# A change to a kernel

A Trainium2 kernel in raw Bass. Each change is traced through the code before it is run; then its result is given, and at the end why.

## The inputs

From the reference program:

~~~python
D_MODEL = 1024
BATCH = 1
SEQ = 256
DEPTH = 2
CHUNK = 64
HEAD_DIM = 64
SWA_HEADS = 8
SWA_KV_HEADS = 2
SWA_GROUP = SWA_HEADS // SWA_KV_HEADS
SWA_WINDOW = 128
SWA_WIN_CHUNKS = (SWA_WINDOW + CHUNK - 1) // CHUNK
RWKV_HEADS = 4
RWKV_W_RANK = 64
RWKV_A_RANK = 64
RWKV_G_RANK = 128
RWKV_GN_EPS = 64e-5
FOX_HEADS = 4
FOX_BLOCK = 128
DSA_HEADS = 4
IDX_HEADS = 4
IDX_DIM = 64
DSA_TOPK_MAX = 256
DSA_BLOCK = 128
D_FF = 2816
N_EXPERTS = 8
TOP_K = 2
D_FF_EXPERT = 1408
N_DENSE = (DEPTH + 1) // 2
N_MOE = DEPTH // 2
N_BRANCHES = 4
DN_ALPHA = (2 * DEPTH) ** 0.25
DN_BETA = (8 * DEPTH) ** -0.25
LN_EPS = 1e-5
ATTN_SCALE = HEAD_DIM ** -0.5
IDX_SCALE = IDX_DIM ** -0.5
IDX_W_SCALE = IDX_HEADS ** -0.5
SWA_Q = SWA_HEADS * HEAD_DIM
SWA_KV = SWA_KV_HEADS * HEAD_DIM
RWKV_W = RWKV_HEADS * HEAD_DIM
FOX_W = FOX_HEADS * HEAD_DIM
DSA_W = DSA_HEADS * HEAD_DIM
MIX_WIDTHS = (SWA_Q, RWKV_W, FOX_W, DSA_W)
MIX_WIDTH = SWA_Q + RWKV_W + FOX_W + DSA_W
D_IN = sum(IN_GROUPS)
def setup_inputs(seed=0):
    out = dict(first_inputs(seed))
    for name, value in second_inputs(seed + 1).items():
        if name != "x":
            out[name + "_2"] = value
    return out
def setup_inputs(seed=0):
    import zlib
    import numpy as np
    out = dict(_drawn_inputs(seed))
    spreads = {}
    factors = {'swa_sinks': 8.0,
     'rwkv_w_up': 8.0,
     'rwkv_a0': 7.995,
     'rwkv_k_k': 8.0,
     'rwkv_k_a': 3.975,
     'rwkv_gn_g': 4.98,
     'rwkv_gn_b': 7.933,
     'gate_bias': 3.769,
     'router_b': 4.769,
     'b_mod_2': 2.89,
     'norm_mix_2': 8.0,
     'moba_q_norm_2': 8.0,
     'moba_k_norm_2': 8.0,
     'moba_out_norm_2': 8.0,
     'diff_q_norm_2': 8.0,
     'diff_k_norm_2': 8.0,
     'diff_lambda_2': 4.545,
     'diff_subln_2': 8.0,
     'norm_ffn_2': 7.114}
    for name, (base, spread) in spreads.items():
        noise = np.random.default_rng([zlib.crc32(name.encode()), seed]).standard_normal(out[name].shape)
        drawn = base * np.exp(spread * noise) if base else spread * noise
        out[name] = __import__('jax').numpy.asarray(drawn.astype(out[name].dtype))
    for name, factor in factors.items():
        out[name] = (out[name] * factor).astype(out[name].dtype)
    return out
~~~

## The kernel

This version passes the check below. Parts that the changes do not touch are left out, as marked.

~~~python
from contextlib import ExitStack, contextmanager
import math
import numpy as np
import concourse.bass as bass
from concourse import mybir
F32 = mybir.dt.float32
U32 = mybir.dt.uint32
I32 = mybir.dt.int32
ALU = mybir.AluOpType
ACT = mybir.ActivationFunctionType
AX = mybir.AxisListType.X
P = 128
D = 1024
KT = D // P
SEQ = 256
NT = SEQ // P
DEPTH = 2
HD = 64
CH = 64
NC = SEQ // CH
FF = 1408
FT = FF // P
STEPS = (FT + 1) // 2
# ... lines 24 to 34 left out
SCALE = HD ** -0.5
DECAY = math.exp(-0.5)
NEG = -1e30
TAKEN = -3e38
ROPE_HALF = 8
ROPE_THETA = 500000.0
# ... lines 41 to 46 stand in the diff
         ("lambda", 256)]
class Signals:
# ... lines 49 to 53 left out
    def sem(self, kind):
        if kind not in self.sems:
            self.sems[kind] = self.ctx.enter_context(self.nc.semaphore(kind))
        return self.sems[kind]
    def made(self, kind, *key, by=1):
        self.count[kind] = self.count.get(kind, 0) + by
        self.value[(kind, key)] = (self.count[kind], self.turn is not None)
        return self.sem(kind), by
    def also(self, kind, *key):
        self.value[(kind, key)] = (self.count[kind], self.turn is not None)
    def ready(self, kind, *key, back=0):
        value, looped = self.known.value[(kind, key)] if self.known else (1, False)
        if looped:
            step, n = self.known.per_turn[kind]
            if self.turn is not None:
                return self.sem(kind), self.turn * step + (value - back * step)
            return self.sem(kind), value + (n - 1) * step
        return self.sem(kind), value
    @contextmanager
    def turns(self, eng, n):
        before = dict(self.count)
# ... lines 75 to 78 left out
        for kind, c in self.count.items():
# ... lines 80 to 83 left out
def build(nc, a, out, known):
    with ExitStack() as ctx:
        S = Signals(nc, ctx, known)
        made, ready = S.made, S.ready
        def sb(name, shape, dt=F32):
            return ctx.enter_context(nc.sbuf_tensor(name, shape, dt))
# ... lines 90 to 92 left out
        oT = sb("oT", [P, 10, SEQ])
# ... lines 94 to 96 left out
        sinks = sb("sinks", [P, DEPTH, 8])
# ... lines 98 to 100 left out
        cond = sb("cond", [P, KT])
# ... lines 102 to 108 stand in the diff
        eye = sb("eye", [P, CH])
# ... lines 110 to 112 left out
        small = sb("small", [P, 256])
        ARENA = 27700
        arena = sb("arena", [P, ARENA])
        psum = ctx.enter_context(nc.psum_tensor("psum", [P, 8, 512], F32))
        top = [0]
        def view(*shape, parts=P, at=None):
            n = int(np.prod(shape))
            o = top[0] if at is None else at
            if at is None:
                top[0] += n
            assert o + n <= ARENA, (o, n)
            v = arena[0:parts, o:o + n]
            names = "abcd"[:len(shape)]
            if len(shape) > 1:
                v = v.rearrange("p (%s) -> p %s" % (" ".join(names), " ".join(names)),
                                **{k: s for k, s in zip(names, shape)})
            return v
# ... lines 130 to 154 left out
        assert top[0] <= gate_at, top[0]
# ... lines 156 to 166 stand in the diff
        mergedT = view(KT, SEQ)
# ... lines 168 to 176 left out
        idxf = small[:, 80:96].rearrange("p (t e) -> p t e", t=NT)
# ... lines 178 to 209 stand in the diff
            return ready("act" if i in (0, 1, 3, 5, 7, 9, 10) else "dve", "in", l, i)
# ... lines 211 to 224 left out
        def kview(w):
            return w.rearrange("(k p) c -> p k c", p=P)
        def hb(h):
            return slice(HD * (h % 2), HD * (h % 2) + HD)
        units1 = ([IN_SWA + UNIT * i for i in range(3)] + [IN_RWKV + UNIT * i for i in range(4)]
                  + [IN_FOX + UNIT * i for i in range(3)] + [IN_DSA, None, IN_DSA + 384])
        def unit_list(segment):
# ... lines 232 to 247 left out
            elif kind in ("out", "out2"):
# ... lines 249 to 258 stand in the diff
                    yield ("in2", l, i), [(0, 256, w[:, :, UNIT * i:UNIT * i + 256])]
        def ffn_units(name, w1, w3, w2):
            for s in range(STEPS):
                n = min(2, FT - 2 * s)
                yield (name, "w1", s), [(0, n * P, kview(w1)[:, :, s * 256:s * 256 + n * P])]
                yield (name, "w3", s), [(0, n * P, kview(w3)[:, :, s * 256:s * 256 + n * P])]
                yield (name, "w2", s), [(None, D, kview(w2)[:, 2 * s:2 * s + n, :])]
        segments = []
# ... lines 267 to 273 stand in the diff
                        a["ffn_w2"][0][p * FF:(p + 1) * FF, :]]
            if seg == "ffn2":
                return [a["w_gate_2"][l][:, p * FF:(p + 1) * FF], a["w_up_2"][l][:, p * FF:(p + 1) * FF],
                        a["w_down_2"][l][p * FF:(p + 1) * FF, :]]
            return [a["exp_w1"][0, p], a["exp_w3"][0, p], a["exp_w2"][0, p]]
# ... lines 279 to 284 left out
        def barrier_of(eng):
            n = [0]
            def come():
                n[0] += 1
                eng.drain()
                eng.sem_inc(S.sem("phase_over"), 1)
                eng.wait_ge(S.sem("phase_over"), 4 * n[0])
# ... lines 292 to 296 left out
        def _(sp):
            take = slot_of()
            order = []
            def load(unit, parts, back=0):
                slot = take()
                if len(order) >= SLOTS:
                    old, old_back = order[-SLOTS]
                    sp.wait_ge(*ready("pe_job", "unit", *old, back=max(old_back, 0)))
                for c0, n, src in parts:
# ... lines 306 to 308 left out
                    else:
                        dst = ring[:, slot, :].rearrange("p (k c) -> p k c", k=KT)[:, :, c0:c0 + n]
# ... lines 311 to 329 stand in the diff
            sp.wait_ge(*ready("dve", "x", "end"))
            sp.dma_start(out[0].rearrange("(t p) d -> p t d", p=P), x[:]).then_inc(S.sem("stored"), 16)
            sp.wait_ge(S.sem("stored"), 16)
        @block.gpsimd
        def _(pool):
            barrier = barrier_of(pool)
            def step(ins):
                ins.then_inc(*made("pool"))
                pool.wait_ge(S.sem("pool"), S.count["pool"])
            def fill_where(t, pattern, cm, base, fill, op=ALU.not_equal):
                step(pool.affine_select(out=t, in_=t, compare_op=op, fill=fill, base=base,
# ... lines 341 to 346 stand in the diff
            for i in range(2):
# ... lines 348 to 363 left out
            for i in range(ROPE_HALF):
# ... lines 365 to 381 stand in the diff
            def step(ins, *key):
                ins.then_inc(*made("act", *key))
# ... lines 384 to 393 left out
            with nc.allow_non_contiguous_dma(reason="small parameters, one column per 128 channels"):
# ... lines 395 to 410 left out
                dma(cond[:], a["c_2"].rearrange("o (k p) -> p (o k)", p=P))
# ... lines 412 to 417 stand in the diff
                    act.wait_ge(*ready("pe_job", "xt", *tag, j))
# ... lines 419 to 421 left out
            def ffn_piece(name, l, p, key, back):
                for s in range(STEPS):
                    n = 256 * min(2, FT - 2 * s)
                    act.wait_ge(*ready("pe_job", "h1", *key, s))
                    if not (p == 0 and s < 2):
                        act.wait_ge(*ready("dve", "g", *(key if s >= 2 else back[0]), (s - 2) % STEPS,
# ... lines 428 to 438 left out
            def gates(l, n, banks):
                for _ in range(n):
                    j = gates_done[0] % 16
                    gates_done[0] += 1
                    cp, b = gate_place(j)
                    act.wait_ge(*ready("pe_job", "gate", l, j))
                    for i in range(2):
                        c = 2 * cp + i
                        step(act.activation(zb[:, b, c, :], psum[:, banks[j % len(banks)], i * 256:i * 256 + 256],
                                            ACT.Identity, bias=prm(l, "gate_b", b * KT + c)), "zb", l, j)
            gates_done = [0]
            def norm_roots(*key):
# ... lines 451 to 483 stand in the diff
# ... lines 484 to 493 left out
                for ct in range(2):
                    step(act.activation(sw[:, ct, :], psum[:, 0, ct * 256:ct * 256 + 256], ACT.Sigmoid,
                                        bias=prm(l, "w0", ct)), "sw", l)
                act.wait_ge(*ready("pe_job", "a_up", l))
                for ct in range(2):
                    step(act.activation(av[:, ct, :], psum[:, 1, ct * 256:ct * 256 + 256], ACT.Sigmoid,
                                        bias=prm(l, "a0", ct)), "a", l)
# ... lines 501 to 504 left out
                step(act.activation(sq[:], psum[:, 3, :].rearrange("p (a b) -> p a b", a=2), ACT.Sqrt,
                                    bias=eps[:, 3:4]), "kk_norm", l)
# ... lines 507 to 563 left out
# ... lines 564 to 570 stand in the diff
# ... lines 571 to 575 left out
                act.dma_start(gains[:, off:off + 256], a["diff_lambda_2"][l].rearrange("i d -> (i d)")
                              .rearrange("(o d) -> o d", o=1).broadcast_to([P, 256])).then_inc(*made("gains", l, by=16))
# ... lines 578 to 584 left out
                for i in range(12):
                    act.wait_ge(*ready("pe_job", "in2", l, i))
                    bank = psum[:, i % 4, :].rearrange("p (t b) -> p t b", t=2)
# ... lines 588 to 619 left out
        def _(pe):
# ... lines 621 to 623 left out
            def job(ins, *key):
                ins.then_inc(*made("pe_job", *key))
            def unit(*key):
                slot = take()
                pe.wait_ge(*ready("slot%d" % slot, "unit", *key))
                return ring[:, slot, :]
            def used(*key):
                S.also("pe_job", "unit", *key)
# ... lines 632 to 677 left out
            def ffn_piece(key, p, back):
                w2 = None
                for s in range(STEPS):
                    n = min(2, FT - 2 * s)
                    for i, (w, what, eng) in enumerate((("w1", "silu", "act"), ("w3", "g", "dve"))):
# ... lines 683 to 685 left out
                        elif p > 0:
                            pe.wait_ge(*ready(eng, what, *back[0], s + STEPS - 2, back=back[1]))
# ... lines 688 to 706 left out
            def out_rows(kind, l, src):
                for k2 in range(4):
                    w = unit(kind, l, k2)
                    for i in range(2):
                        k = 2 * k2 + i
                        for t in range(NT):
                            for h in range(2):
                                ins = pe.matmul(psum[:, 4 + 2 * t + h, :], src[:, k, t * P:t * P + P],
                                                w[:, i * D + h * 512:i * D + h * 512 + 512],
                                                start=(k == 0), stop=(k == KT - 1))
# ... lines 717 to 737 stand in the diff
                    return swa_q[:, hp, :], swa_k[:, hp // 2, :]
                if kind == "fox":
                    return fox_q[:, hp, :], fox_k[:, hp, :]
                if kind == "dsa":
                    return dsa_q[:, hp, :], dsa_k
                if kind == "moba":
                    return qT[:, hp, :], qT[:, 4 + hp, :]
                return qT[:, 8 + hp, :], qT[:, 12 + hp, :]
            def v_of(kind, hp, h, k):
                hd = 2 * hp + h
                if kind == "swa":
                    g = hp // 2
                    return swa_v[:, k, g * HD:g * HD + HD]
                if kind == "fox":
                    return fox_v[:, k, hd * HD:hd * HD + HD]
                if kind == "dsa":
                    return dsa_v[:, k, :]
                if kind == "moba":
# ... lines 756 to 802 stand in the diff
# ... lines 803 to 809 left out
            for l in range(DEPTH):
                turn(x, ("b1", l), None)
                for i in range(13):
                    b = in_bank(i)
                    if i >= 4 and i < 8:
                        pe.wait_ge(*ready("act", "xt", "b1", l, i - 4))
                    elif i >= 8:
                        pe.wait_ge(*in_copied(ready, l, i - 8))
                    if i == 0:
                        pe.wait_ge(*ready("act", "xt", "b1", l, 3))
# ... lines 820 to 1010 left out
# ... lines 1011 to 1034 stand in the diff
                barrier()
# ... lines 1036 to 1059 left out
        def _(dve):
            barrier = barrier_of(dve)
            def step(ins, *key):
                ins.then_inc(*made("dve", *key))
                dve.wait_ge(*here("dve"))
# ... lines 1065 to 1069 left out
            def free(ins, *key):
                ins.then_inc(*made("dve", *key))
            def two(v):
                return v.rearrange("p (a b) -> p a b", a=2)
# ... lines 1074 to 1087 left out
            def ffn_piece(key, p, back, last):
                for s in range(STEPS):
                    n = 256 * min(2, FT - 2 * s)
                    dve.wait_ge(*ready("act", "silu", *key, s))
# ... lines 1092 to 1096 left out
                dve.wait_ge(*ready("pe_job", "down", *key, STEPS - 1))
            def ffn(seg, l):
# ... lines 1099 to 1114 left out
                else:
                    for p in range(2):
                        key = (seg, l, p)
                        ffn_piece(key, p, None, p == 1)
                        for t in range(NT):
                            for h in range(2):
                                xs = x[:, t, h * 512:h * 512 + 512]
                                ys = psum[:, 4 + 2 * t + h, :]
                                if seg == "ffn1":
                                    step(dve.tensor_tensor(xs, ys, xs, ALU.add), "acc", *key)
                                else:
                                    gs = ys_tmp[:, t, h * 512:h * 512 + 512]
# ... lines 1127 to 1182 stand in the diff
                    b = in_bank(i)
                    dve.wait_ge(*ready("pe_job", "in", l, i))
                    bank = psum[:, b, :]
# ... lines 1186 to 1287 left out
                low = slice(0, 4)
                step(dve.tensor_scalar(fox_t[low, 0, :], fox_f[:, 0, :], fbias[:, l:l + 1], None, ALU.add))
# ... lines 1290 to 1309 stand in the diff
                            dst = score if h2 + h == 0 else part
                            step(dve.tensor_scalar(dst[:, 0:nk],
                                                   psum[:, 4 + 2 * qt + h, h2 * 256:h2 * 256 + nk], 0.0,
                                                   dsa_wi[:, qt, 2 * h2 + h:2 * h2 + h + 1], ALU.max, ALU.mult),
# ... lines 1314 to 1327 stand in the diff
                    dve.wait_ge(*ready("act", "sig", l, c))
# ... lines 1329 to 1368 left out
            for dst, quarter in ((1, 0.0), (2, 0.25)):
# ... lines 1370 to 1384 left out
                step(dve.tensor_tensor(ang[:, dst, :], ang[:, dst, :], rope[:, 1, 0:16], ALU.add))
# ... lines 1386 to 1393 stand in the diff
                    step(dve.tensor_reduce(ss16[:, t:t + 1], tok_scaled[:, t, :], AX, ALU.add), "ms", which, l)
# ... lines 1395 to 1407 left out
            for l in range(DEPTH):
# ... lines 1409 to 1411 left out
                for i in range(2):
                    step(dve.tensor_tensor(lp[:, 2 * i, :], lp[:, 2 * i, :], lp[:, 2 * i + 1, :], ALU.mult))
                    step(dve.tensor_reduce(lam[:, i:i + 1], lp[:, 2 * i, :], AX, ALU.add), "lam_sums", l)
# ... lines 1415 to 1421 stand in the diff
                                           par[:, l, b0:b0 + 16], ALU.add))
# ... lines 1423 to 1478 left out
                dve.wait_ge(*ready("pe_job", "out2", l, 3))
# ... lines 1480 to 1490 left out
                    S.also("dve", "x", "end")
# ... lines 1492 to 1503 stand in the diff
# ... lines 1504 to 1516 left out
def kernel(**inputs):
# ... lines 1518 to 1520 left out
    _, known = program(arrays, None, bacc)
    nc, _ = program(arrays, known, bacc)
    r = run(nc, [arrays], core_ids=[0])
    return r.results[0]["out_0"]
~~~

## The check

Each version is built for the chip and then run in the instruction-level simulator with its race detector on. The run must end, and the outputs must be finite and agree with the reference within bounds. A version can fail by a data race, a semaphore race, a deadlock, NaN or inf, wrong values, a read of memory that it has not written, or a refusal by the build. The simulator fills memory that was never written with NaN and refuses most reads of bytes that still belong to an earlier tile.

## Change 1, to the kernel above

~~~diff
--- before.py
+++ after.py
@@ -41,6 +41,9 @@
 SLOTS = 6
 SLOT = 2048
 UNIT = 256
+PACK = 3 * P
+KEYS = [(0, P), (P, SEQ)]
+MOD_UNITS = 6 * D // UNIT
 PARAMS = [("mu", 8), ("w0", 2), ("a0", 2), ("k_k", 2), ("k_a", 2), ("r_k", 2), ("gn_g", 2), ("gn_b", 2),
           ("gate_b", 32), ("norm_mix", 8), ("norm_ffn", 8), ("b_mod", 48)]
 GAINS = [("moba_q", 64), ("moba_k", 64), ("diff_q", 64), ("diff_k", 64), ("moba_out", 64), ("diff_sub", 128),
@@ -102,7 +105,8 @@
         pos = sb("pos", [P, NT], I32)
         ident = sb("ident", [P, P])
         block_ones = sb("block_ones", [P, P])
-        mask = sb("mask", [P, 3, NT, SEQ])
+        mask = sb("mask", [P, 3, PACK])
+        ones = sb("ones", [P, P])
         tri = sb("tri", [P, 2, CH])
         level = sb("level", [P, 6, CH])
         level0 = sb("level0", [P, CH])
@@ -156,11 +160,10 @@
         zb = view(4, KT, SEQ, at=gate_at)
         top[0] = branch_end
         fox_t = view(4, SEQ)
-        select = view(2, 4, SEQ)
         score, picked, part = view(SEQ), view(NT, SEQ), view(SEQ)
-        dsa_bias = view(NT, SEQ)
-        Sm = view(3, 2, SEQ)
-        PT = view(2, 2, NT, P)
+        dsa_bias = view(PACK)
+        Sm = view(4, 2, PACK)
+        PT = view(2, 2, PACK)
         top[0] = 0
         wb = view(10, D)
         prod = view(2, 2, 512)
@@ -178,32 +181,34 @@
         wts = small[:, 96:100].rearrange("p (t e) -> p t e", t=NT)
         e2, turn_no = small[:, 100:102], small[:, 102:103]
         comb, picks = small[:, 104:106], small[:, 106:110].rearrange("p (t e) -> p t e", t=NT)
-        mx, nm, den, es, rc = [small[:, 112 + 6 * i:118 + 6 * i].rearrange("p (b h) -> p b h", b=3)
+        mx, nm, den, es, rc = [small[:, 208 + 8 * i:216 + 8 * i].rearrange("p (b q h) -> p b q h", b=2, q=NT)
                                for i in range(5)]
         m8 = small[:, 144:152]
         ss16, rt16, ri16 = [small[:, 152 + 16 * i:168 + 16 * i] for i in range(3)]
         lam = small[:, 200:208]
         top[0] = 3000
         gains = view(sum(n for _, n in GAINS))
+        grow = view(2, D)
         vtm = view(NT, D)
         qT = view(16, SEQ)
         tq, tsq = view(2, 512), view(2, 512)
         rope = view(6, NT * 4 * ROPE_HALF)
         om = view(NT, D)
-        grow = view(2, D)
-        condb = view(KT, P)
         modT, Amod = view(32), view(2, KT)
         cosb, sinb = view(NT, ROPE_HALF), view(NT, ROPE_HALF)
         ang = view(4, NT * ROPE_HALF)
         angi = ang[:, 3, :].bitcast(I32)
-        Sm2, PT2 = view(3, 2, SEQ), view(2, 2, NT, P)
+        Sm2, PT2 = view(4, 2, PACK), view(2, 2, PACK)
         tok_scaled = view(NT, D)
+        mod_at = ARENA - 3 * SLOT - MOD_UNITS * UNIT
+        modw = view(3, SLOT, at=mod_at)
+        pmod = view(MOD_UNITS, UNIT, at=mod_at + 3 * SLOT)
         ys_tmp = tok_scaled
         oT8 = oT[:, 0:8, :]
         def units_of(seg):
             return UNITS1 if seg == "b1" else UNITS2
-        def pt_bank(seg, i):
-            return 4 if seg == "b1" else 4 + i % 2
+        def o_bank(seg, i):
+            return 6 if seg == "b1" else 6 + i % 2
         def in_bank(i):
             return (4 + i) % 8
         def in_copied(ready, l, i):
@@ -249,10 +254,6 @@
                 w = kview(a["w_out" if kind == "out" else "w_out_2"][l])
                 for k in range(4):
                     yield (kind, l, k), [(None, D, w[:, 2 * k:2 * k + 2, :])]
-            elif kind == "mod":
-                w = kview(a["w_mod_2"][l])
-                for i in range(24):
-                    yield ("mod", l, i), [(0, 256, w[:, :, UNIT * i:UNIT * i + 256])]
             elif kind == "in2":
                 w = kview(a["w_in_2"][l])
                 for i in range(12):
@@ -267,7 +268,7 @@
         for l in range(DEPTH):
             segments += [("in", l), ("gate", l), ("out", l), ("ffn1", l) if l == 0 else ("moe", l)]
         for l in range(DEPTH):
-            segments += [("mod", l), ("in2", l), ("out2", l), ("ffn2", l)]
+            segments += [("in2", l), ("out2", l), ("ffn2", l)]
         def piece_weights(seg, l, p):
             if seg == "ffn1":
                 return [a["ffn_w1"][0][:, p * FF:(p + 1) * FF], a["ffn_w3"][0][:, p * FF:(p + 1) * FF],
@@ -311,19 +312,33 @@
                     inc = made("slot%d" % slot, "unit", *unit, by=16)
                     sp.dma_start(dst, src).then_inc(*inc)
                 order.append((unit, 0))
+            def load_mod(l, first, j):
+                sp.wait_ge(*mod_free(l, first, j))
+                c = (first + j) * UNIT
+                sp.dma_start(modw[:, j % 3, :].rearrange("p (k c) -> p k c", k=KT),
+                             kview(a["w_mod_2"][l])[:, :, bass.ds(c, UNIT)]).then_inc(S.sem("modw%d" % (j % 3)), 16)
+            def mod_free(l, first, j):
+                return S.sem("mod_used"), MOD_UNITS * l + first + j + 1
             for seg, l in segments:
                 if seg in ("ffn1", "ffn2"):
                     for p in range(2):
-                        for unit, parts in ffn_units((seg, l, p), *piece_weights(seg, l, p)):
+                        for n, (unit, parts) in enumerate(ffn_units((seg, l, p), *piece_weights(seg, l, p))):
                             load(unit, parts)
+                            if (seg, l) == ("ffn2", 0) and n % 3 == 2:
+                                if p == 0 and n == 2:
+                                    sp.wait_ge(*ready("act", "silu", "ffn2", 0, 0, 0))
+                                for j in range(2):
+                                    load_mod(1, 0, (p * STEPS + n // 3) * 2 + j)
                 elif seg == "moe":
                     sp.wait_ge(*ready("pe_job", "unit", *order[-1][0]))
                     with S.turns(sp, N_EXP) as e:
                         here = list(ffn_units(("moe", l), a["exp_w1"][0, e], a["exp_w3"][0, e], a["exp_w2"][0, e]))
                         del order[:]
                         order.extend([(unit, 1) for unit, _ in here[-SLOTS:]])
-                        for unit, parts in here:
+                        for n, (unit, parts) in enumerate(here):
                             load(unit, parts)
+                            if n % 6 == 5:
+                                load_mod(0, e * 3, n // 6)
                 else:
                     for unit, parts in unit_list((seg, l)):
                         load(unit, parts)
@@ -341,6 +356,7 @@
                                         pattern=pattern, channel_multiplier=cm))
             for t in (ident, block_ones, eye, level, level0):
                 step(pool.memset(t[:], 0.0))
+            step(pool.memset(ones[:], 1.0))
             step(pool.memset(chunk_gate[:], 1.0))
             step(pool.memset(chunk_gate[:, 0:SEQ:CH], 0.0))
             fill_where(ident[:], [[-1, P]], 1, 0, 1.0)
@@ -365,17 +381,35 @@
                 inv = np.float32(ROPE_THETA) ** (-np.float32(2 * i) / np.float32(2 * ROPE_HALF))
                 step(pool.memset(invf[:, i:i + 1], float(np.float32(inv))))
             step(pool.memset(mask[:], NEG))
-            step(pool.memset(mask[:, 1, :, :], 0.0))
+            step(pool.memset(mask[:, 1, :], 0.0))
             for kind in (0, 2):
                 for t in range(NT):
                     for half in range(2):
                         c = 2 * t + half
                         lo = max(0, c - 2) * CH if kind == 0 else 0
-                        step(pool.memset(mask[HD * half:HD * half + HD, kind, t, lo:(c + 1) * CH], 0.0))
+                        k0 = KEYS[t][0]
+                        step(pool.memset(mask[HD * half:HD * half + HD, kind, k0 + lo:k0 + (c + 1) * CH], 0.0))
             for t in range(NT):
-                fill_where(mask[:, 1, t, :], [[-1, SEQ]], 1, P * t, NEG, ALU.is_ge)
-            for _ in range(N_BARRIERS):
-                barrier()
+                k0, nk = KEYS[t]
+                fill_where(mask[:, 1, k0:k0 + nk], [[-1, nk]], 1, P * t, NEG, ALU.is_ge)
+            def modulation(l):
+                for j in range(MOD_UNITS):
+                    pool.wait_ge(S.sem("modw%d" % (j % 3)), 16 * (MOD_UNITS // 3 * l + j // 3 + 1))
+                    w = modw[:, j % 3, :]
+                    step(pool.tensor_tensor(w.rearrange("p (k c) -> p k c", k=KT),
+                                            w.rearrange("p (k c) -> p k c", k=KT),
+                                            cond[:].unsqueeze(2).broadcast_to([P, KT, UNIT]), ALU.mult))
+                    step(pool.tensor_tensor(w[:, 0:1024], w[:, 0:1024], w[:, 1024:2048], ALU.add))
+                    step(pool.tensor_tensor(w[:, 0:512], w[:, 0:512], w[:, 512:1024], ALU.add))
+                    pool.tensor_tensor(pmod[:, j, :], w[:, 0:256], w[:, 256:512], ALU.add)\
+                        .then_inc(S.sem("mod_used"), 1)
+            pool.sem_inc(S.sem("mod_used"), 3)
+            for b in range(N_BARRIERS):
+                barrier()
+                if b == 2 * 6 - 1:
+                    modulation(0)
+                if b == 3 * 6 - 1:
+                    modulation(1)
         @block.scalar
         def _(act):
             barrier = barrier_of(act)
@@ -412,6 +446,7 @@
                 dma(pos[:], a["positions_2"].rearrange("o (t p) -> p (o t)", p=P))
             act.wait_ge(S.sem("param"), S.count["param"])
             act.wait_ge(S.sem("x_in"), 16)
+            step(act.activation(cond[:], cond[:], ACT.Silu), "cond")
             barrier()
             def transposed(tag):
                 for j in range(4):
@@ -451,33 +486,28 @@
                 act.wait_ge(*ready("dve", "var", *key))
                 step(act.activation(sd, mv[:, :, 1], ACT.Sqrt, bias=eps[:, 0:1]), "sd", *key)
             def attention(l, units, Sb, PTb, seg):
-                for i, u in enumerate(units):
-                    nk = P * (u[2] + 1)
-                    b = i % 3
+                n = len(units)
+                for i in range(n + 2):
+                    if i < n:
+                        u, b = units[i], i % 2
+                        act.wait_ge(*ready("dve", "nm", seg, l, u))
+                        for qt, (k0, nk) in enumerate(KEYS):
+                            for h in range(2):
+                                s = Sb[:, i % 4, h, k0:k0 + nk]
+                                step(act.activation(s, s, ACT.Exp, bias=nm[:, b, qt, h:h + 1],
+                                                    accum_out=den[:, b, qt, h:h + 1]), "exp", seg, l, u)
+                        if u[0] == "swa":
+                            step(act.activation(es[:, b], es[:, b], ACT.Exp), "exp", seg, l, u)
                     if seg == "b1" and i in G[7]:
-                        gates(l, 1, (5,))
-                    act.wait_ge(*ready("dve", "nm", seg, l, u))
-                    for h in range(2):
-                        step(act.activation(Sb[:, b, h, 0:nk], Sb[:, b, h, 0:nk], ACT.Exp,
-                                            bias=nm[:, b, h:h + 1], accum_out=den[:, b, h:h + 1]),
-                             "exp", seg, l, u)
-                    if u[0] == "swa":
-                        for h in range(2):
-                            hd = 2 * u[1] + h
-                            step(act.activation(es[:, b, h:h + 1], sinks[:, l, hd:hd + 1], ACT.Exp,
-                                                bias=nm[:, b, h:h + 1]), "exp", seg, l, u)
-                    if i >= 1:
-                        v = units[i - 1]
-                        turned(v, l, seg, i - 1, PTb)
-                turned(units[-1], l, seg, len(units) - 1, PTb)
+                        gates(l, 1, (7,))
+                    if i >= 2:
+                        turned(units[i - 2], l, seg, i - 2, PTb)
             def turned(v, l, seg, i, PTb):
                 act.wait_ge(*ready("pe_job", "pt", seg, l, v))
                 if i >= 2:
                     act.wait_ge(*ready("pe_job", "o", seg, l, units_of(seg)[i - 2]))
                 nh = 1 if v[0] == "diff" else 2
-                n = v[2] + 1
-                bank = psum[:, pt_bank(seg, i), 0:nh * NT * P].rearrange("p (h k q) -> p h k q", h=nh, k=NT)
-                step(act.copy(PTb[:, i % 2, 0:nh, 0:n, :], bank[:, :, 0:n, :]), "pt", seg, l, v)
+                step(act.copy(PTb[:, i % 2, 0:nh, :], psum[:, 4:4 + nh, 0:PACK]), "pt", seg, l, v)
             for l in range(DEPTH):
                 load_rows(l, a["ln_g"][l, 0], a["ln_b"][l, 0], "ln1", l)
                 transposed(("b1", l))
@@ -564,7 +594,6 @@
             act.wait_ge(*ready("dve", "angles"))
             step(act.activation(sinb[:].rearrange("p a b -> p (a b)"), ang[:, 1, :], ACT.Sin), "rope")
             step(act.activation(cosb[:].rearrange("p a b -> p (a b)"), ang[:, 2, :], ACT.Sin), "rope")
-            step(act.activation(cond[:], cond[:], ACT.Silu), "cond")
             for l in range(DEPTH):
                 off = 0
                 for name, key in (("moba_q_norm_2", 64), ("moba_k_norm_2", 64), ("diff_q_norm_2", 64),
@@ -717,21 +746,22 @@
                     job(ins, kind, l, k2)
                     used(kind, l, k2)
             def scores(l, seg, i, u):
-                kind, hp, qt = u
-                nk = P * (qt + 1)
+                kind, hp = u
                 if i >= 2:
                     pe.wait_ge(*ready("dve", "sm", seg, l, units_of(seg)[i - 2]))
+                q, k = qk_of(kind, hp)
                 for h in range(2):
                     hd = 2 * hp + h
-                    q, k = qk_of(kind, hp)
-                    dst = psum[:, 2 * (i % 2) + h, 0:nk]
-                    ins = pe.matmul(dst, q[hb(h), qt * P:qt * P + P], k[hb(h), 0:nk],
-                                    start=True, stop=(kind != "fox"))
-                    if kind == "fox":
-                        four = slice(HD * h, HD * h + 4)
-                        pe.matmul(dst, select[four, 1, hd, 0:P], fox_t[four, 3, 0:nk], start=False, stop=False)
-                        ins = pe.matmul(dst, fox_t[four, 3, qt * P:qt * P + P], select[four, 0, hd, 0:nk],
-                                        start=False, stop=True)
+                    four = slice(HD * h, HD * h + 4)
+                    head = ident[four, HD * h + hd:HD * h + hd + 1]
+                    for qt, (k0, nk) in enumerate(KEYS):
+                        dst = psum[:, 2 * (i % 2) + h, k0:k0 + nk]
+                        ins = pe.matmul(dst, q[hb(h), qt * P:qt * P + P], k[hb(h), 0:nk],
+                                        start=True, stop=(kind != "fox"))
+                        if kind == "fox":
+                            pe.matmul(dst, head.broadcast_to([4, P]), fox_t[four, 1, 0:nk], start=False, stop=False)
+                            ins = pe.matmul(dst, fox_t[four, 0, qt * P:qt * P + P], head.broadcast_to([4, nk]),
+                                            start=False, stop=True)
                 job(ins, "s", seg, l, u)
             def qk_of(kind, hp):
                 if kind == "swa":
@@ -756,47 +786,48 @@
                     return vtm[:, k, hd * HD:hd * HD + HD]
                 return vtm[:, k, 512 + hp * P:512 + hp * P + P]
             def turn_probs(l, seg, i, u, Sb):
-                kind, hp, qt = u
+                kind, hp = u
                 pe.wait_ge(*ready("dve", "p", seg, l, u))
+                if i >= 1:
+                    pe.wait_ge(*ready("act", "pt", seg, l, units_of(seg)[i - 1]))
+                for h in range(1 if kind == "diff" else 2):
+                    for o in range(0, PACK, P):
+                        ins = pe.transpose(psum[:, 4 + h, o:o + P], Sb[:, i % 4, h, o:o + P], ident[:])
+                job(ins, "pt", seg, l, u)
+            def weigh(l, seg, i, u, PTb):
+                kind, hp = u
+                pe.wait_ge(*ready("act", "pt", seg, l, u))
                 lag = 1 if seg == "b1" else 2
                 if i >= lag:
-                    pe.wait_ge(*ready("act", "pt", seg, l, units_of(seg)[i - lag]))
-                for h in range(1 if kind == "diff" else 2):
-                    for k in range(qt + 1):
-                        o = (h * NT + k) * P
-                        ins = pe.transpose(psum[:, pt_bank(seg, i), o:o + P], Sb[:, i % 3, h, k * P:k * P + P], ident[:])
-                job(ins, "pt", seg, l, u)
-            def weigh(l, seg, i, u, PTb):
-                kind, hp, qt = u
-                pe.wait_ge(*ready("act", "pt", seg, l, u))
-                if i >= 2:
-                    pe.wait_ge(*ready("dve", "o", seg, l, units_of(seg)[i - 2]))
-                b = 6 + i % 2
-                for h in range(1 if kind == "diff" else 2):
-                    for k in range(qt + 1):
-                        probs = PTb[:, i % 2, h, k, :]
-                        if seg == "b1":
-                            ins = pe.matmul(psum[hb(h), b, 0:P], v_of(kind, hp, h, k), probs,
-                                            start=(k == 0), stop=(k == qt))
-                        else:
-                            n = P if kind == "diff" else HD
-                            ins = pe.matmul(psum[:, b, h * HD:h * HD + n], probs, v_of(kind, hp, h, k),
-                                            start=(k == 0), stop=(k == qt))
+                    pe.wait_ge(*ready("dve", "o", seg, l, units_of(seg)[i - lag]))
+                b = o_bank(seg, i)
+                for qt, (k0, nk) in enumerate(KEYS):
+                    for h in range(1 if kind == "diff" else 2):
+                        for k in range(qt + 1):
+                            probs = PTb[:, i % 2, h, k0 + k * P:k0 + k * P + P]
+                            if seg == "b1":
+                                ins = pe.matmul(psum[hb(h), b, qt * P:qt * P + P], v_of(kind, hp, h, k), probs,
+                                                start=(k == 0), stop=(k == qt))
+                            else:
+                                n = P if kind == "diff" else HD
+                                o = qt * P + h * HD
+                                ins = pe.matmul(psum[:, b, o:o + n], probs, v_of(kind, hp, h, k),
+                                                start=(k == 0), stop=(k == qt))
                 job(ins, "o", seg, l, u)
             def attention(l, seg, Sb, PTb):
                 units = units_of(seg)
                 n = len(units)
-                for i in range(n + 2):
-                    if seg == "b1" and i in G[7]:
-                        gates(l, 1, (5,))
+                for i in range(n + 3):
                     if i < n:
-                        if units[i] == ("fox", 0, 0):
+                        if units[i] == ("fox", 0):
                             pe.wait_ge(*ready("dve", "fox_c", l))
                         scores(l, seg, i, units[i])
-                    if 1 <= i < n + 1:
-                        turn_probs(l, seg, i - 1, units[i - 1], Sb)
-                    if i >= 2:
-                        weigh(l, seg, i - 2, units[i - 2], PTb)
+                    if seg == "b1" and i in G[7]:
+                        gates(l, 1, (7,))
+                    if 2 <= i < n + 2:
+                        turn_probs(l, seg, i - 2, units[i - 2], Sb)
+                    if i >= 3:
+                        weigh(l, seg, i - 3, units[i - 3], PTb)
             def turn_qk(l, i):
                 n = QK.index(i)
                 pe.wait_ge(*ready("dve", "roped", l, i))
@@ -1011,24 +1042,18 @@
                 ffn("ffn1" if l == 0 else "moe", l)
                 barrier()
             for l in range(DEPTH):
-                pe.wait_ge(*ready("dve", "condb"))
-                for i in range(24):
-                    w = unit("mod", l, i)
-                    part_, j = divmod(i, 4)
+                for j in range(MOD_UNITS):
+                    part_, q = divmod(j, 4)
                     if part_ in (2, 5):
-                        b = 1 + 2 * (part_ // 3) + j // 2
-                        for k in range(KT):
-                            ins = pe.matmul(psum[:, b, (j % 2) * 256:(j % 2) * 256 + 256], condb[:, k, :],
-                                            w[:, k * 256:k * 256 + 256], start=(k == 0), stop=(k == KT - 1))
+                        b = 1 + 2 * (part_ // 3) + q // 2
+                        ins = pe.matmul(psum[:, b, (q % 2) * 256:(q % 2) * 256 + 256], ones[:], pmod[:, j, :],
+                                        start=True, stop=True)
                     else:
-                        col = {0: 0, 1: 8, 3: 16, 4: 24}[part_] + 2 * j
+                        col = {0: 0, 1: 8, 3: 16, 4: 24}[part_] + 2 * q
                         for s in range(2):
-                            for k in range(KT):
-                                ins = pe.matmul(psum[:, 0, col + s:col + s + 1],
-                                                w[:, k * 256 + s * P:k * 256 + s * P + P], cond[:, k:k + 1],
-                                                start=(k == 0), stop=(k == KT - 1))
-                    job(ins, "mod", l, i)
-                    used("mod", l, i)
+                            ins = pe.matmul(psum[:, 0, col + s:col + s + 1], pmod[:, j, s * P:s * P + P],
+                                            ones[:, 0:1], start=True, stop=True)
+                job(ins, "mod", l)
                 barrier()
                 pe.wait_ge(*ready("dve", "xs", "mix", l))
                 turn(tok_scaled, ("mix", l), None)
@@ -1127,56 +1152,61 @@
                                     step(dve.tensor_tensor(gs, ys, grow[:, 1, h * 512:h * 512 + 512], ALU.mult))
                                     step(dve.tensor_tensor(xs, gs, xs, ALU.add), "acc", *key)
             def scores_in(l, seg, i, u, Sb):
-                kind, hp, qt = u
-                nk, b = P * (qt + 1), i % 3
+                kind, hp = u
+                b = i % 2
                 dve.wait_ge(*ready("pe_job", "s", seg, l, u))
-                if i >= 3:
-                    dve.wait_ge(*ready("pe_job", "pt", seg, l, units_of(seg)[i - 3]))
-                m = dsa_bias[:, qt, :] if kind == "dsa" else mask[:, 0 if kind == "swa" else 1, qt, :]
-                s = Sb[:, b, :, 0:nk]
-                step(dve.scalar_tensor_tensor(out=s, in0=psum[:, 2 * (i % 2):2 * (i % 2) + 2, 0:nk], scalar=SCALE,
-                                              in1=m[:, 0:nk].unsqueeze(1).broadcast_to([P, 2, nk]),
+                if i >= 4:
+                    dve.wait_ge(*ready("pe_job", "pt", seg, l, units_of(seg)[i - 4]))
+                m = dsa_bias if kind == "dsa" else mask[:, 0 if kind == "swa" else 1, :]
+                s = Sb[:, i % 4]
+                step(dve.scalar_tensor_tensor(out=s, in0=psum[:, 2 * b:2 * b + 2, 0:PACK], scalar=SCALE,
+                                              in1=m.unsqueeze(1).broadcast_to([P, 2, PACK]),
                                               op0=ALU.mult, op1=ALU.add), "sm", seg, l, u)
-                step(dve.tensor_reduce(mx[:, b, :], s, AX, ALU.max))
+                for qt, (k0, nk) in enumerate(KEYS):
+                    step(dve.tensor_reduce(mx[:, b, qt, :], s[:, :, k0:k0 + nk], AX, ALU.max))
                 if kind == "swa":
-                    step(dve.tensor_tensor(mx[:, b, :], mx[:, b, :], sinks[:, l, 2 * hp:2 * hp + 2], ALU.max))
-                step(dve.tensor_scalar(nm[:, b, :], mx[:, b, :], -1.0, None, ALU.mult), "nm", seg, l, u)
+                    sink = sinks[:, l, 2 * hp:2 * hp + 2].unsqueeze(1).broadcast_to([P, NT, 2])
+                    step(dve.tensor_tensor(mx[:, b], mx[:, b], sink, ALU.max))
+                    step(dve.tensor_tensor(es[:, b], sink, mx[:, b], ALU.subtract))
+                step(dve.tensor_scalar(nm[:, b], mx[:, b], -1.0, None, ALU.mult), "nm", seg, l, u)
             def probs(l, seg, i, u, Sb):
-                kind, hp, qt = u
-                nk, b = P * (qt + 1), i % 3
+                kind, hp = u
+                b = i % 2
                 dve.wait_ge(*ready("act", "exp", seg, l, u))
                 if kind == "swa":
-                    step(dve.tensor_tensor(den[:, b, :], den[:, b, :], es[:, b, :], ALU.add))
-                step(dve.reciprocal(rc[:, b, :], den[:, b, :]))
-                s = Sb[:, b, :, 0:nk]
+                    step(dve.tensor_tensor(den[:, b], den[:, b], es[:, b], ALU.add))
+                step(dve.reciprocal(rc[:, b], den[:, b]))
                 if kind == "diff":
-                    step(dve.tensor_scalar(rc[:, b, 1:2], rc[:, b, 1:2], lam[:, 5:6], None, ALU.mult))
-                    step(dve.tensor_scalar(s[:, 1, :], s[:, 1, :], rc[:, b, 1:2], None, ALU.mult))
-                    step(dve.scalar_tensor_tensor(out=s[:, 0, :], in0=s[:, 0, :], scalar=rc[:, b, 0:1],
-                                                  in1=s[:, 1, :], op0=ALU.mult, op1=ALU.add), "p", seg, l, u)
-                else:
-                    step(dve.tensor_tensor(s, s, rc[:, b, :].unsqueeze(2).broadcast_to([P, 2, nk]), ALU.mult),
-                         "p", seg, l, u)
+                    step(dve.tensor_scalar(rc[:, b, :, 1], rc[:, b, :, 1], lam[:, 5:6], None, ALU.mult))
+                for qt, (k0, nk) in enumerate(KEYS):
+                    s = Sb[:, i % 4, :, k0:k0 + nk]
+                    if kind == "diff":
+                        step(dve.tensor_scalar(s[:, 1, :], s[:, 1, :], rc[:, b, qt, 1:2], None, ALU.mult))
+                        step(dve.scalar_tensor_tensor(out=s[:, 0, :], in0=s[:, 0, :], scalar=rc[:, b, qt, 0:1],
+                                                      in1=s[:, 1, :], op0=ALU.mult, op1=ALU.add), "p", seg, l, u)
+                    else:
+                        free(dve.tensor_tensor(s, s, rc[:, b, qt, :].unsqueeze(2).broadcast_to([P, 2, nk]),
+                                               ALU.mult), "p", seg, l, u)
             def outs(l, seg, i, u):
-                kind, hp, qt = u
+                kind, hp = u
                 dve.wait_ge(*ready("pe_job", "o", seg, l, u))
-                bank = psum[:, 6 + i % 2, 0:P]
+                bank = psum[:, o_bank(seg, i), 0:SEQ]
                 if seg == "b1":
                     tile = {"swa": 0, "fox": 6, "dsa": 8}[kind] + hp
-                    free(dve.tensor_copy(oT[:, tile, qt * P:qt * P + P], bank), "o", seg, l, u)
+                    free(dve.tensor_copy(oT[:, tile, :], bank), "o", seg, l, u)
                 else:
                     c0 = (0 if kind == "moba" else 512) + hp * P
-                    step(dve.tensor_copy(om[:, qt, c0:c0 + P], bank), "o", seg, l, u)
+                    step(dve.tensor_copy(om[:, :, c0:c0 + P], two(bank)), "o", seg, l, u)
             def attention(l, seg, Sb):
                 units = units_of(seg)
                 n = len(units)
-                for i in range(n + 3):
+                for i in range(n + 4):
                     if i < n:
                         scores_in(l, seg, i, units[i], Sb)
+                    if i >= 4:
+                        outs(l, seg, i - 4, units[i - 4])
                     if 1 <= i < n + 1:
                         probs(l, seg, i - 1, units[i - 1], Sb)
-                    if i >= 3:
-                        outs(l, seg, i - 3, units[i - 3])
             for l in range(DEPTH):
                 step(dve.memset(raw[:, :, 0:1], 0.0))
                 for i in (2, 4, 6, 8, 11, 12, 13):
@@ -1290,20 +1320,15 @@
                 step(dve.tensor_scalar(fox_t[low, 2, :], fox_t[low, 0, :], -1.0, None, ALU.mult))
                 step(dve.tensor_tensor(fox_t[low, 1, :], fox_t[low, 0, :], fox_t[low, 2, :], ALU.max), "fox_abs", l)
                 step(dve.tensor_scalar(fox_t[low, 0, :], fox_t[low, 0, :], 0.0, None, ALU.min))
-                for h in range(4):
-                    for i, val in enumerate((1.0 / SCALE, -1.0 / SCALE)):
-                        for p0 in (0, HD):
-                            step(dve.tensor_scalar(select[p0:p0 + 4, i, h, :],
-                                                   ident[p0:p0 + 4, p0 + h:p0 + h + 1].broadcast_to([4, SEQ]), val,
-                                                   None, ALU.mult))
                 dve.wait_ge(*ready("act", "fox_ln", l))
                 step(dve.tensor_tensor(fox_t[low, 0, :], fox_t[low, 0, :], fox_t[low, 1, :], ALU.subtract))
                 step(dve.memset(fox_t[low, 2, :], 1.0))
                 step(dve.tensor_tensor_scan(fox_t[low, 3, :], fox_t[low, 2, :], fox_t[low, 0, :], 0.0, ALU.mult,
                                             ALU.add))
-                step(dve.tensor_copy(fox_t[HD:HD + 4, 3, :], fox_t[low, 3, :]), "fox_c", l)
-                for qt in range(NT):
-                    nk = P * (qt + 1)
+                for i, val in enumerate((1.0 / SCALE, -1.0 / SCALE)):
+                    for four in (low, slice(HD, HD + 4)):
+                        step(dve.tensor_scalar(fox_t[four, i, :], fox_t[low, 3, :], val, None, ALU.mult), "fox_c", l)
+                for qt, (k0, nk) in enumerate(KEYS):
                     dve.wait_ge(*ready("pe_job", "idx", l, qt))
                     for h2 in range(2):
                         for h in range(2):
@@ -1314,14 +1339,14 @@
                                  "pick", l, qt)
                             if h2 + h:
                                 step(dve.tensor_tensor(score[:, 0:nk], score[:, 0:nk], part[:, 0:nk], ALU.add))
-                    step(dve.tensor_tensor(score[:, 0:nk], score[:, 0:nk], mask[:, 2, qt, 0:nk], ALU.add))
+                    step(dve.tensor_tensor(score[:, 0:nk], score[:, 0:nk], mask[:, 2, k0:k0 + nk], ALU.add))
                     src = score[:, 0:nk]
                     for rnd in range(TOPK // 8):
                         step(dve.max(m8, src))
                         step(dve.match_replace(picked[:, rnd % 2, 0:nk], m8, src, TAKEN))
                         src = picked[:, rnd % 2, 0:nk]
                     step(dve.tensor_tensor(part[:, 0:nk], src, score[:, 0:nk], ALU.is_equal))
-                    step(dve.tensor_scalar(dsa_bias[:, qt, 0:nk], part[:, 0:nk], NEG, None, ALU.mult))
+                    step(dve.tensor_scalar(dsa_bias[:, k0:k0 + nk], part[:, 0:nk], NEG, None, ALU.mult))
                 attention(l, "b1", Sm)
                 barrier()
                 for c in range(KT):
@@ -1386,8 +1411,6 @@
                 step(dve.tensor_scalar(rope[:, 1, 0:16], ang[:, dst, :], -math.pi, 2 * math.pi, ALU.is_lt, ALU.mult))
                 step(dve.tensor_tensor(ang[:, dst, :], ang[:, dst, :], rope[:, 1, 0:16], ALU.add))
                 step(dve.tensor_scalar(ang[:, dst, :], ang[:, dst, :], PI_IN, -PI_IN, ALU.min, ALU.max), "angles")
-            dve.wait_ge(*ready("act", "cond"))
-            step(dve.tensor_copy(condb[:], cond[:].unsqueeze(2).broadcast_to([P, KT, P])), "condb")
             def rms_rows(which, l):
                 for t in range(NT):
                     step(dve.tensor_tensor(tok_scaled[:, t, :], x[:, t, :], x[:, t, :], ALU.mult))
@@ -1415,7 +1438,7 @@
                 dve.wait_ge(*ready("act", "lam", l))
                 step(dve.tensor_tensor(lam[:, 4:5], lam[:, 3:4], lam[:, 2:3], ALU.subtract))
                 step(dve.tensor_scalar(lam[:, 5:6], lam[:, 4:5], -lam_init, None, ALU.add))
-                dve.wait_ge(*ready("pe_job", "mod", l, 23))
+                dve.wait_ge(*ready("pe_job", "mod", l))
                 for seg_, c0 in ((0, 0), (1, 24)):
                     b0 = poff["b_mod"][0] + c0
                     step(dve.tensor_tensor(modT[:, 16 * seg_:16 * seg_ + 16], psum[:, 0, 16 * seg_:16 * seg_ + 16],
@@ -1492,12 +1515,9 @@
                 barrier()
         return S
 QK = [0, 1, 2, 3, 6, 7, 8, 9]
-UNITS1 = ([("swa", hp, qt) for hp in range(4) for qt in range(NT)]
-          + [("fox", hp, qt) for hp in range(2) for qt in range(NT)]
-          + [("dsa", hp, qt) for hp in range(2) for qt in range(NT)])
-UNITS2 = ([("moba", hp, qt) for hp in range(4) for qt in range(NT)]
-          + [("diff", hp, qt) for hp in range(4) for qt in range(NT)])
-G = [2, 1, 1, 2, (1, 1, 1, 1, 0), (1, 1, 0, 0), 1, (4, 8, 12)]
+UNITS1 = [("swa", hp) for hp in range(4)] + [("fox", hp) for hp in range(2)] + [("dsa", hp) for hp in range(2)]
+UNITS2 = [("moba", hp) for hp in range(4)] + [("diff", hp) for hp in range(4)]
+G = [2, 1, 1, 2, (1, 1, 1, 1, 0), (1, 1, 0, 0), 2, (3, 6)]
 assert G[0] + G[1] + G[2] + G[3] + sum(G[4]) + sum(G[5]) + G[6] + len(G[7]) == 16
 N_BARRIERS = 1 + DEPTH * 6 + DEPTH * 6
 _INS = ["x", "w_in", "swa_sinks", "rwkv_mu", "rwkv_w0", "rwkv_w_up", "rwkv_a0", "rwkv_a_up", "rwkv_g_up",
~~~

### Trace

1. Diff in order.
 - Constants: `PACK`=384, `KEYS`=[(0,128),(128,256)], `MOD_UNITS`=24. `mask` becomes [P,3,384]; `ones` is new.
 - Branch-1 arena: `select` removed, `dsa_bias`, `Sm`, `PT` resized; softmax statistics move to `small[208:248]`.
 - Branch-2 arena: `grow` moved up, `condb` removed, `Sm2`/`PT2` larger, `modw` and `pmod` at fixed places near the top. `o_bank` replaces `pt_bank`.
 - SP: "mod" ring units removed; `load_mod` with semaphores `modw0..2` and `mod_used`.
 - Pool: packed masks, `modulation(0)` after barrier b=11, `modulation(1)` after b=17. ACT: SiLU of `cond` moved before the first barrier; attention restaggered.
 - PE: both query tiles per unit, fox operands from `ident`, modulation from `pmod`. DVE: packed softmax, fox rows, `condb` removed. Units become 8 per branch; `G` changes.

2. Are packed masks right? For t=1, k0=128, nk=256: the causal fill has `base` 128 over 256 keys, at columns 128..383. Window fills write `k0+lo : k0+(c+1)*CH`; c=3 gives 192..383. `dsa_bias[:, k0:k0+nk]` covers 0..127 and 128..383. All 384 columns are written before the packed read.

3. Is the fox term unchanged? Row i=0 gets c/SCALE and i=1 gets -c/SCALE on partitions 0..3 and 64..67. `ident[four, HD*h+hd]` selects row hd. Multiplying by `fox_t[four,1]` gives -c_k/SCALE, and by `fox_t[four,0]` gives c_q/SCALE, as `select` did. PE waits "fox_c", whose last record covers all four writes. The three matmuls of one qt finish their group before the next `start=True` in that bank, and the Trainium skill's PSUM page says `first_mm` clears bits but not data.

4. Pipeline rotation: PE at trip i does scores(i), turn(i-2), weigh(i-3); ACT exp(i), turned(i-2); DVE scores_in(i), outs(i-4), probs(i-1).
 - i=0: s(0), nm(0), exp(0).
 - i=4: `Sb[0]` is reused after "pt"(0), issued at PE trip 2. `nm[0]` was last consumed by exp(2), which probs(2) waits for, and `den[0]` by probs(2), already run at DVE trip 3.
 - Branch 1 weigh(3) at PE trip 6 waits "o"(2), from DVE trip 6, after scores_in(6), whose s(6) PE has already issued. No cycle.
 - Last: n=8, PE trip 10 weighs 7, DVE trip 11 copies 7, ACT trip 9 turns 7.
 Banks: scores 0-3, transposes 4-5, output 6, gate 7. The gate at PE trip 3 follows "sm"(1), hence after the indexer's reads of bank 7. `G` sums 2+1+1+2+4+2+2+2=16. PE's gate body is left out. The two `free` multiplies write disjoint columns, and "p" records the later one.

5. Branch 1 space: 1024+1024+384+3072+1536=7040 floats against the former 7168. No growth into what follows.

6. Semaphore counts for modulation. `pool.sem_inc(mod_used, 3)`; load j of layer 0 waits for j+1. j=0,1,2 pass on 3; j=3 needs 4, so one finished unit, freeing slot 0. Layer 1, j=3: 28=3+24+1. Pool waits `modw0` for 16*(8l+j//3+1). The mixture loop yields 3 loads per expert times 8 = 24. Each DMA to a slot follows the previous consumer, so no two in-flight DMAs share a semaphore. SP never waits before barrier 12 for Pool's progress, since the first expert's three loads pass. No hang here.

7. Where do `modw` and `pmod` lie? From `top[0] = 3000`: gains 704 to 3704; grow to 5752; vtm to 7800; qT to 11896; tq and tsq to 13944; rope 384 to 14328; om to 16376; modT and Amod to 16424; cosb and sinb to 16456; ang to 16520; Sm2 3072 to 19592; PT2 1536 to 21128; tok_scaled 21128..23176. `mod_at`=27700-6144-6144=15412. Slot 0 is 15412..17460, slot 1 to 19508, slot 2 19508..21556; `pmod` 21556..27700. The end fits exactly in ARENA, so the `view` assert passes. But slot 0 covers cosb/sinb, and slot 2 plus `pmod[0..6]` cover `tok_scaled`, which is also `ys_tmp`.

8. Does anyone touch `ys_tmp` during `modulation(1)`? Six barriers per layer follow the first, so b=17 is the fifth of second-part layer 0 and Pool works during its ffn2. SP loads those weights inside that same `("ffn2", 0)` segment, starting after "silu" of step 0. DVE's printed ffn branch, after each `ffn_piece`, executes `gs = ys_tmp[:, t, h*512:...]` and `step(dve.tensor_tensor(gs, ys, grow...))`. For t=0,h=0 this writes 21128..21640, meeting slot 2 in 21128..21556 and pmod[0] in 21556..21640.

9. Is that ordered? Question: could the ring dependency order it? SP issues j=0,1 at n=2; 2,3 at n=5; up to 8,9 at n=14 and 10,11 at n=17. j=9 waits until units through 6 finish, before unit 17 is loaded, and DVE waits "down" of step 5, which needs unit 17. So pmod[0..6] writes do precede the first DVE write. They are then overwritten, finite but wrong.
 Slot 2 differs. j=11 is issued after unit 17, waiting only on `mod_used` ≥ 36. The DMA into 19508..21556 and Pool's multiply there have no link to DVE's `ys_tmp` writes after piece 0; `mod_free` counts Pool only, and DVE waits only on ready PE/ACT/DVE work. Unit 17 was queued before j=11, so its arrival orders nothing about j=11. Two unordered writes to the same SBUF bytes: this race exists on every schedule.

10. Further damage: cosb/sinb are made once, outside the layer loop ("angles" and "rope" are printed at function level), and slot 0 overwrites them before layer 1. The lines using them in layer 1 are left out. Earlier, modulation(0) fills the same range during the mixture layer; its other tenants and DVE's moe body are left out. At the second part's start, `rms_rows` writes `tok_scaled` over pmod[0..6], but its call site is left out, so its order against PE's `pmod` read is undecided.

11. New operands: Pool ops use SBUF only; `ones` matmuls contract 128 partitions, N≤256, single-matmul groups; `cond` SiLU precedes the barrier Pool joins. Legal.

12. Weighing: attention, masks and counts hold. The arena overlap is certain from printed sizes. In ffn2 of second-part layer 0, DVE's `ys_tmp` write is unordered with the slot 2 DMA and Pool work; the clobbered pmod and rope tables would only show later as wrong values. The forecast is a data race met first.

Verdict before the run: it fails with a data race (chance of passing: 6 in 100).

### Result

The version failed with a data race.

~~~text
RaceCondition: Single-core race (core 0)
WRITE(arena) without proper synchronization with prior op READ(arena) which is Pool instruction #215, but this WRITE is only synchronized with Pool instructions through #209.
Prior Instruction I-1156 :  PL TensorTensor wait:S[pool]>=177 out=[dt.float32@arena_set+19508:[[27700, 128], [1, 1024]]] in=[dt.float32@arena_set+19508:[[27700, 128], [1, 1024]], dt.float32@arena_set+20532:[[27700, 128], [1, 1024]]] op=AluOpType.add  update:S[pool]++1
Current Instruction I-10320 : DVE TensorTensor wait:S[pe_job]>=516 out=[dt.float32@arena_set+21128:[[27700, 128], [1, 512]]] in=[dt.float32@psum_set+2048:[[4096, 128], [1, 512]], dt.float32@arena_set+4728:[[27700, 128], [1, 512]]] op=AluOpType.mult  update:S[dve]++1
~~~

## Trying a fix

Steps 7 to 9 found this: Pool #215 reads slot 2 at 19508..20532, while DVE writes `ys_tmp` at 21128, inside slot 2, synchronized only through #209. `tok_scaled`, `cosb` and `sinb` must lie below `mod_at`; waits would not keep the overwritten values.

~~~diff
--- before.py
+++ after.py
@@ -192,13 +192,13 @@
         vtm = view(NT, D)
         qT = view(16, SEQ)
-        tq, tsq = view(2, 512), view(2, 512)
+        tok_scaled = view(NT, D)
         rope = view(6, NT * 4 * ROPE_HALF)
-        om = view(NT, D)
         modT, Amod = view(32), view(2, KT)
         cosb, sinb = view(NT, ROPE_HALF), view(NT, ROPE_HALF)
         ang = view(4, NT * ROPE_HALF)
         angi = ang[:, 3, :].bitcast(I32)
+        tq, tsq = view(2, 512), view(2, 512)
+        om = view(NT, D)
         Sm2, PT2 = view(4, 2, PACK), view(2, 2, PACK)
-        tok_scaled = view(NT, D)
         mod_at = ARENA - 3 * SLOT - MOD_UNITS * UNIT
         modw = view(3, SLOT, at=mod_at)
~~~

`tok_scaled` becomes 11896..13944; `rope`, `modT`, `Amod`, the rope tables and `ang` end at 14472, below `mod_at` 15412. Only `tq`, `tsq`, `om`, `Sm2` and `PT2` share the modulation range, and they are likely idle from the ffn2 silu to the barrier after the `pmod` reads. The total stays 23176. The risk is a left-out tenant around 11896 during the feed-forward, or a left-out early use of `tq`; a pass is likely. Chance of passing: 84 in 100.

The patched version passed the check.

The run confirms that the new layout passes, though the version was not run on a chip. The patch cures the fault by separating the bytes and keeps Pool's overlap with ffn2. Two corrections: the read that meets 21128 is the second operand, `in=[... arena_set+20532`, not 19508..20532; and for the reported race `tok_scaled` itself need not move, since `ys_tmp` alone could name other scratch. Whether its `rms_rows` writes would then be ordered against PE's read of `pmod` rests on left-out lines. Moving the tables was not tested alone. That the views sharing the modulation range are idle rests on left-out lines, and so does the idleness of the first part's views there during `modulation(0)`, which the try did not count.

## Why change 1 failed

Where two engines access the same bytes and at least one of them writes, something must order the two accesses; otherwise their addresses must be disjoint. Here DVE's only path to Pool's progress is SP's ring order, which stops at the units that `mod_free` counted before the last ring load. Before the change these weights used the ring, so no Pool staging lay beside `ys_tmp`.

A chip would be harmed too: the Trainium skill's architecture page calls unsynchronized access to the same memory by independent engines a real hazard, and by code order DVE also overwrites `pmod[0..6]` (not run).

The trace in hindsight. The forecast was right, and steps 7 to 9 decided it. Step 9 argued from the DMA and multiply of j=11; the message names an earlier slot 2 user, a Pool add likely of unit 8, left unordered in the same way. Its claim that units 0..6 are ordered fits "through #209". Step 10's overwrite of `cosb` and `sinb` follows from the printed sizes, but its harm rests on left-out uses; the patched version places these tables below the staging, and no run tested them alone. Its `rms_rows` doubt falls away there, since `tok_scaled` no longer meets `pmod`; whether it was a fault before stays undecided.

To carry over. When work moves to another engine and its buffers are pinned with `at=`, add up the bump allocations beneath them and check every view and alias, such as `ys_tmp`, that is used in the phase it now overlaps or holds a value that must outlive that phase. Then find which wait, if any, orders each pair, counting only the progress that the waits on that path imply.
